# A change to a kernel

A Trainium2 kernel in Tile. Each change is traced through the code before it is run; then its result is given, and at the end why.

## The inputs

From the reference program:

~~~python
D_MODEL = 1024
BATCH = 1
SEQ = 1024
DEPTH = 2
SC_GROUPS = 8
SC_WIDTH = 512
SC_WIDTH_CONV = 3
CF_GROUPS = 8
CF_WIDTH = 512
CF_WIDTH_CONV = 31
EV_IN = 3 * SC_WIDTH + 2 * CF_WIDTH
EV_OUT_IN = SC_WIDTH + CF_WIDTH
LRU_HEADS = 8
LRU_WIDTH = 512
LRU_BLOCK = LRU_WIDTH // LRU_HEADS
LRU_CONV = 4
LRU_C = 8.0
DIL_PATTERNS = ((128, 1), (512, 4), (2048, 16))
N_DIL_GROUPS = len(DIL_PATTERNS)
DIL_HEADS = 4
DIL_HEAD_DIM = 64
DIL_OUT = DIL_HEADS * DIL_HEAD_DIM
DIL_QKV = N_DIL_GROUPS * DIL_OUT
ATTN_BLOCK = 128
OD_IN = 2 * LRU_WIDTH + 3 * DIL_QKV
OD_OUT_IN = LRU_WIDTH + DIL_OUT
D_FF = 2816
FFN_CONV = 3
N_EVEN = (DEPTH + 1) // 2
N_ODD = DEPTH // 2
EPS = 1e-6
kernel_name = "hybrid_conv_lru_dilated_trunk"
_drawn_inputs = setup_inputs
def setup_inputs(seed: int = 0) -> dict:
    key = jax.random.key(seed)
    ks = iter(jax.random.split(key, 40))
    f32 = jnp.float32
    def nrm(shape, fan_in):
        return jax.random.normal(next(ks), shape, f32) * (fan_in ** -0.5)
    def gain(shape):
        return 1.0 + 0.05 * jax.random.normal(next(ks), shape, f32)
    def bias(shape):
        return 0.01 * jax.random.normal(next(ks), shape, f32)
    u = jax.random.uniform(next(ks), (N_ODD, LRU_WIDTH), f32, minval=0.9, maxval=0.999)
    a0 = u ** (1.0 / LRU_C)
    lam = jnp.log(a0) - jnp.log1p(-a0)
    return {
        "x": jax.random.normal(next(ks), (BATCH, SEQ, D_MODEL), f32),
        "mix_norm_g": gain((DEPTH, D_MODEL)),
        "ffn_norm_g": gain((DEPTH, D_MODEL)),
        "ev_w_in": nrm((N_EVEN, D_MODEL, EV_IN), D_MODEL),
        "ev_sc_conv_w": nrm((N_EVEN, SC_WIDTH_CONV, SC_WIDTH), SC_WIDTH_CONV),
        "ev_cf_conv_w": nrm((N_EVEN, CF_WIDTH_CONV, CF_WIDTH), CF_WIDTH_CONV),
        "ev_cf_conv_b": bias((N_EVEN, CF_WIDTH)),
        "ev_cf_ln_g": gain((N_EVEN, CF_WIDTH)),
        "ev_cf_ln_b": bias((N_EVEN, CF_WIDTH)),
        "ev_w_out": nrm((N_EVEN, EV_OUT_IN, D_MODEL), EV_OUT_IN),
        "od_w_in": nrm((N_ODD, D_MODEL, OD_IN), D_MODEL),
        "od_lru_conv_w": nrm((N_ODD, LRU_CONV, LRU_WIDTH), LRU_CONV),
        "od_lru_conv_b": bias((N_ODD, LRU_WIDTH)),
        "od_lru_wa": nrm((N_ODD, LRU_HEADS, LRU_BLOCK, LRU_BLOCK), LRU_BLOCK),
        "od_lru_ba": bias((N_ODD, LRU_WIDTH)),
        "od_lru_wx": nrm((N_ODD, LRU_HEADS, LRU_BLOCK, LRU_BLOCK), LRU_BLOCK),
        "od_lru_bx": bias((N_ODD, LRU_WIDTH)),
        "od_lru_lam": lam,
        "od_q_norm_g": gain((N_ODD, DIL_HEAD_DIM)),
        "od_k_norm_g": gain((N_ODD, DIL_HEAD_DIM)),
        "od_w_out": nrm((N_ODD, OD_OUT_IN, D_MODEL), OD_OUT_IN),
        "ffn_w_gate": nrm((DEPTH, D_MODEL, D_FF), D_MODEL),
        "ffn_w_up": nrm((DEPTH, D_MODEL, D_FF), D_MODEL),
        "ffn_conv_w": nrm((DEPTH, FFN_CONV, D_FF), FFN_CONV),
        "ffn_conv_b": bias((DEPTH, D_FF)),
        "ffn_w_down": nrm((DEPTH, D_FF, D_MODEL), D_FF),
    }
def setup_inputs(seed=0):
    import zlib
    import numpy as np
    out = dict(_drawn_inputs(seed))
    spreads = {}
    factors = {'ev_cf_conv_b': 4.472,
     'ev_cf_ln_b': 8.0,
     'od_lru_conv_b': 2.811,
     'od_lru_ba': 64.0,
     'od_lru_bx': 55.104,
     'od_q_norm_g': 8.0,
     'od_k_norm_g': 8.0,
     'ffn_conv_b': 8.0}
    for name, (base, spread) in spreads.items():
        noise = np.random.default_rng([zlib.crc32(name.encode()), seed]).standard_normal(out[name].shape)
        drawn = base * np.exp(spread * noise) if base else spread * noise
        out[name] = __import__('jax').numpy.asarray(drawn.astype(out[name].dtype))
    for name, factor in factors.items():
        out[name] = (out[name] * factor).astype(out[name].dtype)
    return out
~~~

## The kernel

This version passes the check below. Parts that the changes do not touch are left out, as marked.

~~~python
import math
from contextlib import ExitStack
import numpy as np
import concourse.bass as bass
import concourse.tile as tile
from concourse import mybir
from concourse._compat import with_exitstack
F32 = mybir.dt.float32
F32R = mybir.dt.float32r
AF = mybir.ActivationFunctionType
ALU = mybir.AluOpType
AX = mybir.AxisListType
# ... lines 13 to 16 left out
KD = D // P
EPS = 1e-6
NEG = -1.0e30
DFF = 2816
NF = DFF // P
# ... lines 22 to 35 left out
U_F = (28, 28 + 66 + 26 + 6)
# ... lines 37 to 39 left out
NU = U_F[1] + 66
@with_exitstack
def trunk(ctx, tc, x, wpk, par, wgate, masks, ident, out):
    nc = tc.nc
    cpool = ctx.enter_context(tc.tile_pool(name="cpool", bufs=1))
    hpool = ctx.enter_context(tc.tile_pool(name="hpool", bufs=8))
    xpool = ctx.enter_context(tc.tile_pool(name="xpool", bufs=1))
    npool = ctx.enter_context(tc.tile_pool(name="npool", bufs=1))
    wpool = ctx.enter_context(tc.tile_pool(name="wpool", bufs=4))
    rpool = ctx.enter_context(tc.tile_pool(name="rpool", bufs=2))
    dpool = ctx.enter_context(tc.tile_pool(name="dpool", bufs=1, space=bass.MemoryType.DRAM))
# ... lines 51 to 56 left out
    def g_tile(dt=F32):
        return E["g"].tile([P, 1024], dt, tag="g", name=nm("g"))
    def x_tile(slot, a=4, b=512):
        return xpool.tile([P, a, b], F32, tag=f"x{slot}", name=nm("x"))
    class X:
# ... lines 62 to 68 left out
    def e_tile(dt=F32):
        return E["e"].tile([P, 1024], dt, tag="e", name=nm("e"))
    def mm_tile():
        return E["mm"].tile([P, 1024], F32, tag="mm", name=nm("mm"))
    def tr_tile(shape):
        return E["tr"](shape)
    def open_g(st):
        E["g"] = st.enter_context(tc.tile_pool(name=nm("gp"), bufs=8, reuse_waits="tile"))
    def open_e(st):
        E["e"] = st.enter_context(tc.tile_pool(name=nm("ep"), bufs=7, reuse_waits="tile"))
        E["t"] = lambda: e_tile()[:, 0:512]
    def t_tile():
        return E["t"]()
    def open_side(st):
        for key, bufs in (("hy", 2), ("r2", 2), ("tp", 2)):
            E[key] = st.enter_context(tc.tile_pool(name=nm(key + "p"), bufs=bufs, side="right", reuse_waits="tile"))
        E["t"] = lambda: E["tp"].tile([P, 512], F32, tag="tp", name=nm("tp"))
    def open_gate(st):
        for key, bufs in (("s", 6), ("ts", 4)):
            E[key] = st.enter_context(tc.tile_pool(name=nm(key + "p"), bufs=bufs, side="left", reuse_waits="tile"))
        open_tr(st, 2)
    def open_down(st):
        E["rd"] = st.enter_context(tc.tile_pool(name=nm("rdp"), bufs=8, side="left", reuse_waits="tile"))
        E["ud"] = st.enter_context(
            tc.tile_pool(name=nm("udp"), bufs=2, space=bass.MemoryType.PSUM, reuse_waits="tile"))
# ... lines 94 to 97 left out
        return wpool.tile([P, 4, 512], F32R, tag="w", name=nm("w"))
    def u_tile():
        return E["u"].tile([P, 512], F32, tag="u", name=nm("u"))
    def open_psum(st, mm_bufs, tr_bufs):
        E["mm"] = st.enter_context(
            tc.tile_pool(name=nm("mmp"), bufs=mm_bufs, space=bass.MemoryType.PSUM, reuse_waits="tile"))
        open_tr(st, tr_bufs)
    def open_tr(st, tr_bufs):
        trp = st.enter_context(
            tc.tile_pool(name=nm("trp"), bufs=tr_bufs, space=bass.MemoryType.PSUM, reuse_waits="tile"))
# ... lines 108 to 114 left out
    stw, ste = ExitStack(), ExitStack()
    stp = ExitStack()
    open_g(stw)
    open_e(ste)
    open_psum(stp, 3, 2)
    raws = {}
    def raw_tile():
        return rpool.tile([P, 1024], F32, tag="raw", name=nm("raw"))
    def fetch(u):
        raw = raw_tile()
# ... lines 125 to 130 left out
    def split(raw, alloc, parts=(slice(0, 1024),)):
# ... lines 132 to 137 left out
        raw = raws.pop(u) if u in raws else fetch(u)
        return split(raw, alloc, cuts) if u == U_EVIN else split(raw, alloc)
    xs = [X(2 * hf) for hf in range(2)]
# ... lines 141 to 161 left out
    xscr = [dpool.tile([2, P, KD, 512], F32, name=f"xscr{i}") for i in range(3)]
    fscr = [dpool.tile([NF // 2, 7, P, 512], F32, name=f"fscr{i}") for i in range(2)]
# ... lines 164 to 172 left out
    def mm(o, l, r, st, sp):
        nc.tensor.matmul(o, lhsT=l, rhs=r, start=st, stop=sp)
    def colvec(sm, nt, scale):
# ... lines 176 to 178 left out
        rs = cpool.tile([P, nt], F32, tag=f"rs{nt}", bufs=4, name=nm("rs"))
# ... lines 180 to 225 left out
    class Fast(Norm):
# ... lines 227 to 229 left out
        def tiles(self, name):
            if name not in self.op:
                a = {"T1": hy_tile, "T2": hw_tile, "T3": hw_tile}.get(name, h_tile)
# ... lines 233 to 239 left out
        def put1(self):
# ... lines 241 to 247 left out
            yield
# ... lines 249 to 252 left out
            yield
# ... lines 254 to 256 left out
            yield
# ... lines 258 to 261 left out
            yield
            for k in range(4):
                t4 = x0(4 + k)
                nc.vector.scalar_tensor_tensor(t4, t4, self.gain(4 + k), x1(k), ALU.mult, ALU.subtract)
                self.split("T4", k, t4)
            yield
# ... lines 268 to 288 left out
    def in_first(units, norm, hooks):
        pss, ws = [], []
        for hf in range(2):
            for i, u in enumerate(units):
# ... lines 293 to 295 left out
                in_part(pss[i], ws[i], norm.hT, hf, lambda k: hooks.get((hf, i, k), lambda: None)())
# ... lines 297 to 321 left out
    def r_tile():
        return g_tile(F32R)
    def spill(xs, n):
        def f(hf, c):
            nc.sync.dma_start(xscr[n][hf, :, c, :], xs[hf].c(c))
        return f
    def early_gate(layer, f, alloc=None):
        raw = fetch(U_F[layer] + 2 * f)
        return (raw,) + split(raw, alloc)
    class Weights:
        def __init__(self, u, early=None):
            self.made = {}
            if early is None:
                gate = fetch(u)
            else:
                gate, hi, lo = early
                for name, c in (("A11", slice(0, 512)), ("A12", slice(512, 1024))):
                    self.made[name] = (hi[:, c], lo[:, c])
            up = E["r2"].tile([P, 1024], F32, tag="r2", name=nm("r2"))
            nc.sync.dma_start(up, wpk[u + 1])
            self.s = {"A11": gate[:, 0:512], "A12": gate[:, 512:1024],
                      "A21": up[:, 0:512], "A22": up[:, 512:1024]}
        SUMS = {"S1": ("A21", "A22", ALU.add), "S2": ("S1", "A11", ALU.subtract),
                "S4": ("A12", "S2", ALU.subtract), "S3": ("A21", "A11", ALU.subtract)}
        def get(self, name):
            if name not in self.s:
                a, b, op = self.SUMS[name]
                self.s[name] = E["ts"].tile([P, 512], F32, tag="ts", name=nm("ts"))
                nc.vector.tensor_tensor(self.s[name], self.s[a], self.s[b], op)
            if name in self.made:
                return self.made.pop(name)
            w = E["s"].tile([P, 2, 512], F32R, tag="s", name=nm("s"))
            nc.scalar.copy(w[:, 0, :], self.s[name])
            nc.vector.tensor_sub(w[:, 1, :], self.s[name], w[:, 0, :].bitcast(F32))
            return w[:, 0, :], w[:, 1, :]
    def product(bank, w, b, first):
        (wh, wl), (bh, bl) = w, b
        for k in range(4):
            c = slice(k * P, (k + 1) * P)
            for j, (l, r) in enumerate(((wh[:, c], bh), (wh[:, c], bl), (wl[:, c], bh))):
                nc.tensor.matmul(bank, lhsT=l, rhs=r[:, k, :], start=first and k + j == 0,
                                 stop=k == 3 and j == 2, skip_group_check=True)
    def gate_up(layer, f, norm, w, slots):
        w, op = w or Weights(U_F[layer] + 2 * f), norm.op
        X, Y, Z = u_tile(), u_tile(), u_tile()
        lo, hi = slice(0, 512), slice(512, 1024)
        v, late = {}, []
        def evac(fn):
            late.append(fn) if f < 2 else fn()
        def flush():
            while late:
                late.pop(0)()
        def first():
            wa = x_tile(slots[0])
            v["g"], v["s5"], v["s1"] = wa[:, 0:2, :].rearrange("p a b -> p (a b)"), wa[:, 2, :], wa[:, 3, :]
            nc.scalar.copy(v["s1"], X)
        def gate():
            wb = x_tile(slots[1])
            v["t"], v["d"] = wb[:, 0:2, :].rearrange("p a b -> p (a b)"), wb[:, 2, :]
            g, t = v["g"], v["t"]
            nc.vector.tensor_mul(g, g, norm.br)
            nc.scalar.activation(t, g, AF.Identity, bias=pc(f"fb{layer}", f), scale=pc(f"fw{layer}", 44 + f))
            conv_rest(t, g, lambda i: pc(f"fw{layer}", 22 * i + f), 3)
            nc.scalar.activation(t, t, AF.Silu)
            nc.vector.tensor_mul(t, t, norm.br)
        product(X, w.get("A11"), op["B11"], True)
        evac(first)
        yield
        product(Y, w.get("A12"), op["B21"], True)
        evac(lambda: nc.vector.tensor_add(v["g"][:, lo], v["s1"], Y))
        yield
        product(Z, w.get("S1"), op["T1"], True)
        evac(lambda: nc.scalar.copy(v["s5"], Z))
        yield
        flush()
        s6 = v["s1"]
        product(X, w.get("S2"), op["T2"], False)
        nc.scalar.copy(s6, X)
        yield
        product(Z, w.get("S4"), op["B22"], False)
        nc.vector.tensor_add(v["g"][:, hi], s6, Z)
        if f >= 2:
            gate()
        yield
        s5 = v["s5"]
# ... lines 407 to 416 stand in the diff
            nc.vector.scalar_tensor_tensor(a[:, lo], X, -1.0, t[:, lo], ALU.mult, ALU.mult)
            nc.vector.tensor_add(d, a[:, lo], a[:, hi])
            nc.sync.dma_start(fs[0], a[:, hi])
            nc.sync.dma_start(fs[5], a[:, lo])
            for i in (2, 3, 4):
                nc.sync.dma_start(fs[i], d)
        else:
            nc.vector.tensor_mul(a[:, lo], t[:, lo], X)
            nc.vector.tensor_sub(d, a[:, lo], a[:, hi])
            nc.sync.dma_start(fs[1], a[:, hi])
            nc.sync.dma_start(fs[6], a[:, lo])
            nc.gpsimd.dma_start(fs[3], a[:, lo], accum_op=ALU.add)
            nc.gpsimd.dma_start(fs[5], a[:, lo], accum_op=ALU.add)
            nc.gpsimd.dma_start(fs[4], d, accum_op=ALU.add)
        yield
    def down(layer, xin, make, between):
        NK = NF // 2
        steps = [(l, k) for l in range(4) for k in range(NK)]
        kp, raw, ops = {}, {}, {}
        hk = {}
        def keep(k):
            if k not in kp:
                if k < 2:
                    hk[k] = h_tile().bitcast(F32)
                    kp[k] = hk[k][:, 0:2, :]
                else:
                    q = -(k // 2)
                    if q not in hk:
                        hk[q] = h_tile().bitcast(F32)
                    kp[k] = hk[q][:, 2 * (k % 2):2 * (k % 2) + 2, :]
            return kp[k]
        def load(i):
            l, k = steps[i]
            u = U_F[layer] + 44 + 2 * k
            fs = fscr[layer][k]
            def rd():
                return E["rd"].tile([P, 2, 512], F32, tag="rd", name=nm("rd"))
            def rr():
                return rpool.tile([P, 2, 512], F32, tag="raw", name=nm("raw"))
            def acts(j):
                b = hk[i][:, 2:4, :] if i < 2 else rr() if i < 4 else rd()
                nc.sync.dma_start(b, fs[j:j + 2].rearrange("s p c -> p s c"))
                return b
            if l == 0:
                w = keep(k)
                nc.sync.dma_start(w, wpk[u:u + 2, :, 0:512].rearrange("u p c -> p u c"))
                raw[i] = (w, acts(0))
            elif l == 1:
                w = rd()
                nc.sync.dma_start(w, wpk[u:u + 2, :, 512:1024].rearrange("u p c -> p u c"))
                raw[i] = (w, acts(2))
            elif l == 2:
                w = rd()
                nc.sync.dma_start(w[:, 0, :], wpk[u, :, 512:1024])
                raw[i] = (w, acts(5))
            else:
                w = rd()
                nc.sync.dma_start(w[:, 0, :], wpk[u + 1, :, 512:1024])
                nc.sync.dma_start(w[:, 1, :], fs[4])
                raw[i] = (w,)
        def operands(i):
            l, k = steps[i]
            r, kt = list(raw.pop(i)), kp[k]
            if l == 1:
                w = r[0]
                nc.vector.tensor_add(w[:, 0, :], w[:, 0, :], w[:, 1, :])
                nc.vector.tensor_sub(w[:, 1, :], w[:, 0, :], kt[:, 0, :])
                nc.vector.tensor_sub(kt[:, 1, :], w[:, 1, :], kt[:, 1, :])
            elif l == 2:
                nc.vector.tensor_sub(kt[:, 0, :], kt[:, 0, :], r[0][:, 0, :])
                r[0] = kt
            al = h_tile if i == 0 else hy_tile if i % 3 == 1 else hw_tile
            hi, lo = al(), al()
            for j, src in enumerate(r):
                c = slice(2 * j, 2 * j + 2)
                nc.scalar.copy(hi[:, c, :], src)
                nc.vector.tensor_sub(lo[:, c, :], src, hi[:, c, :].bitcast(F32))
            ops[i] = (hi, lo)
        LA, LO = 4, 2
        load(0)
        load(1)
        yield
        operands(0)
        for i in range(2, LA):
            load(i)
        yield
        xs, done = [X(2 * hf) for hf in range(2)], None
        for hf, h in ((1, 0), (0, 0), (0, 1), (1, 1)):
            for c in (4 * h, 4 * h + 2):
                nc.sync.dma_start(xs[hf].c(c, 2), xin[hf, :, c:c + 2, :])
        M = 4
        bx = [E["tr"]([P, 512]) if m < 2 else u_tile() for m in range(M)]
        bz = [u_tile() for _ in range(M)]
        def times(bank, o, w, b, first):
            hi, lo = o
            for m in range(M):
                c = slice(m * P, (m + 1) * P)
                for j, (l, r) in enumerate(((hi, hi), (hi, lo), (lo, hi))):
                    nc.tensor.matmul(bank[m], lhsT=l[:, w, c], rhs=r[:, b, :], start=first and j == 0,
                                     stop=j == 2, skip_group_check=True)
        def to_x(hf, c, bank, op=ALU.add):
            v = xs[hf].c(c)
            nc.vector.tensor_tensor(v, v, bank, op)
        operands(1)
        for i, (l, k) in enumerate(steps):
            if i + LA < len(steps):
                load(i + LA)
            if i + LO < len(steps):
# ... lines 525 to 531 stand in the diff
                px, pz = (lambda: times(bx, o, l % 2, 2 + l % 2, i == 0),
                          lambda: times(bz, o, 1 - l % 2, 3 - l % 2, k == 0 and l < 2))
                for f in (pz, px) if (l, k) == (2, NK - 1) else (px, pz):
                    f()
            if k < NK - 1:
                continue
            if l == 0:
                for m in range(M):
                    to_x(1, m, bx[m])
                for m in range(M):
                    to_x(1, m, bz[m])
            elif l == 1:
                for m in range(M):
                    to_x(0, m, bx[m])
                for m in range(M):
                    to_x(0, 4 + m, bz[m], ALU.subtract)
            elif l == 2:
# ... lines 549 to 558 stand in the diff
                for m in range(M):
                    done(1, m)
                for m in range(M):
# ... lines 562 to 573 stand in the diff
        (l0, h0), (l1, h1) = norm.xs[0].slots, norm.xs[1].slots
# ... lines 575 to 589 stand in the diff
                d = down(layer, xin, make, between)
                next(d)
            elif n == len(order) - 3:
                next(d)
        st2.close()
        st3 = ExitStack()
        open_down(st3)
        next(d)
        st3.close()
        st.close()
    def mixer0(xs, norm, hooks):
        hT = norm.hT
        us, taps, ptaps = [], [], []
        NPT = 9
        def cf_evac(j, pa, pg):
            sg, t = e_tile(), g_tile()
            nc.vector.tensor_mul(sg, norm.br, pg)
            nc.scalar.activation(sg, sg, AF.Sigmoid)
            nc.vector.tensor_mul(sg, sg, norm.br)
            nc.vector.tensor_mul(t, sg, pa)
            u = e_tile()
            nc.scalar.activation(u, t, AF.Identity, bias=pc("cfb", j), scale=pc("cfw", 4 * 30 + j))
            us.append(u)
            def dve(s):
                return lambda: nc.vector.scalar_tensor_tensor(
                    u[:, s:], t[:, :S - s], pc("cfw", 4 * (30 - s) + j), u[:, s:], ALU.mult, ALU.add)
            box = {}
            def pool(s):
                def f():
                    w = pc("cfw", 4 * (30 - s) + j)
                    if s == 1:
                        box["a"] = g_tile()
                        nc.vector.memset(box["a"][:, 0:1], 0.0)
                        nc.scalar.activation(box["a"][:, 1:], t[:, :S - 1], AF.Identity, scale=w)
                    else:
                        tmp = e_tile()
                        nc.scalar.activation(tmp[:, s:], t[:, :S - s], AF.Identity, scale=w)
                        nc.gpsimd.dma_start(box["a"][:, s:], tmp[:, s:], accum_op=ALU.add)
                return f
            ptaps.extend(pool(s) for s in range(1, NPT + 1))
            taps.extend(dve(s) for s in range(NPT + 1, 31))
            taps.append(lambda: nc.vector.tensor_add(u, u, box["a"]))
        def run(n, m):
            for _ in range(min(m, len(ptaps))):
                ptaps.pop(0)()
            for _ in range(min(n, len(taps))):
                taps.pop(0)()
        cf = [U_EVIN + i for i in range(8)]
        pa0, pg0, pa1 = in_first(cf[:3], norm, hooks)
        cf_evac(0, pa0, pg0)
        run(6, 3)
        pg1 = in_unit(cf[3], hT)
        cf_evac(1, pa1, pg1)
        run(6, 3)
        for j in (2, 3):
            pa = in_unit(cf[2 * j], hT)
            run(6, 3)
            pg = in_unit(cf[2 * j + 1], hT)
            cf_evac(j, pa, pg)
            run(6, 3)
        ysc = []
        for j in range(4):
            u = U_EVIN + 8 + 3 * j
            pcv = in_unit(u, hT)
            c = e_tile()
            nc.vector.tensor_mul(c, norm.br, pcv)
            nc.vector.tensor_mul(c, c, norm.br)
# ... lines 657 to 663 stand in the diff
            run(6, 3)
            pb = in_unit(u + 2, hT)
            nc.vector.tensor_mul(t, t, pb)
            ysc.append(split(t, r_tile))
            run(6, 3)
        run(1000, 1000)
        parts = [(ysc[k], load_w(U_EVOUT + k)) for k in range(4)]
        def out_sc(i):
            out_pair(xs, i // 4, i % 4, parts)
        def colsum(on, sm):
            ps = mm_tile()
            for hf in range(2):
                s = slice(hf * 512, (hf + 1) * 512)
                mm(ps[:, s], on, sm[:, s], True, True)
            return ps
        sm = e_tile()
        nc.gpsimd.tensor_add(sm, us[0], us[1])
        nc.gpsimd.tensor_add(sm, sm, us[2])
        nc.vector.tensor_add(sm, sm, us[3])
        out_sc(0)
        pm = colsum(one1, sm)
        sq = e_tile()
        for j in range(4):
            nc.vector.scalar_tensor_tensor(us[j], pm, -1.0 / 512.0, us[j], ALU.mult, ALU.add)
        for j in range(4):
            if j == 0:
                nc.scalar.activation(sq, us[j], AF.Square)
            else:
                s2 = e_tile()
                nc.scalar.activation(s2, us[j], AF.Square)
                nc.gpsimd.tensor_add(sq, sq, s2)
        for T in (1, 2, 3):
            out_sc(T)
        rs = colvec(sq, 8, 1.0 / 512.0)
        dg = e_tile()
        diag(dg, rs, 8)
        for T in (4, 5):
            out_sc(T)
        pr = colsum(one1, dg)
        vh, vl = rows4(), rows4()
        ycf = []
        for j in range(4):
            nc.vector.tensor_mul(us[j], us[j], pr)
            nc.scalar.activation(us[j], us[j], AF.Silu, bias=pc("lnb", j), scale=pc("lng", j))
            nc.scalar.copy(vh[j], us[j])
            nc.vector.tensor_sub(vl[j], us[j], vh[j].bitcast(F32))
            ycf.append((vh[j], vl[j]))
        for T in (6, 7):
            out_sc(T)
        return [(ycf[k], load_w(U_EVOUT + 4 + k)) for k in range(4)]
    def lru(norm):
        hT = norm.hT
        lam = parm[:, _C["lam"]:_C["lam"] + 4]
        sp = cpool.tile([P, 4], F32, name="sp")
        ab = cpool.tile([P, 4], F32, name="ab")
        z = cpool.tile([P, 4], F32, name="zz")
        z2 = cpool.tile([P, 4], F32, name="z2")
        nc.vector.scalar_tensor_tensor(ab, lam, -1.0, lam, ALU.mult, ALU.min)
# ... lines 722 to 733 left out
        nc.vector.tensor_scalar(sp, sp, 4.0, None, ALU.mult)
        graw = raw_tile()
        nc.sync.dma_start(graw, wgate)
        gh, gl = split(graw, lambda: e_tile(F32R))
        xca, ra = ([t[:, j, :] for t in (x_tile(i, 2, 1024), x_tile(i + 1, 2, 1024)) for j in range(2)] for i in (0, 2))
        def conv(j, px):
            xc = xca[j]
            xb = e_tile()
            nc.vector.tensor_mul(xb, norm.br, px)
            nc.scalar.activation(xc, xb, AF.Identity, bias=pc("lrb", j), scale=pc("lrw", 12 + j))
            conv_rest(xc, xb, lambda i: pc("lrw", 4 * i + j), 4)
            return xc, split(xc, lambda: e_tile(F32R))
        def gates(j, xc, xp):
            xh, xl = xp
            gts = []
            for gi, bn in ((0, "ba"), (1, "bx")):
                c = slice((4 * gi + j) * P, (4 * gi + j + 1) * P)
                gt = g_tile() if gi else ra[j]
                for hf in range(2):
                    s = slice(hf * 512, (hf + 1) * 512)
                    ps = tr_tile([P, 512])
                    mm(ps, gh[:, c], xh[:, s], True, False)
                    mm(ps, gh[:, c], xl[:, s], False, False)
                    mm(ps, gl[:, c], xh[:, s], False, True)
                    nc.scalar.activation(gt[:, s], ps, AF.Sigmoid, bias=pc(bn, j))
                gts.append(gt)
            r, ix = gts
            nc.gpsimd.tensor_mul(ix, ix, xc)
            nc.scalar.activation(r, r, AF.Tanh, scale=sp[:, j:j + 1])
            return r, ix, xc
        def recip(r, ix, rc):
            for q in range(4):
                s = slice(q * 256, (q + 1) * 256)
                nc.vector.tensor_scalar(rc[:, s], r[:, s], 1.0, None, ALU.add)
                nc.vector.reciprocal(rc[:, s], rc[:, s])
        def scan(r, ix, rc):
            nc.scalar.activation(r, r, AF.Sqrt)
            nc.vector.scalar_tensor_tensor(r, r, 2.0, rc, ALU.mult, ALU.mult)
            nc.gpsimd.tensor_mul(ix, ix, r)
            nc.vector.tensor_scalar(rc, rc, 2.0, -1.0, ALU.mult, ALU.add)
            nc.vector.tensor_tensor_scan(r, rc, ix, 0.0, ALU.mult, ALU.add)
            return r
        pxs = in_first([U_LRU + j for j in range(3)], norm,
                       {(1, 0, 4): lambda: norm.prep(1), (1, 1, 2): lambda: norm.spread(1)})
        cv = [conv(j, pxs[j]) for j in range(3)]
        cv.append(conv(3, in_unit(U_LRU + 3, hT)))
        conv_end = last_lo[0].ins
        ys, sts = [], []
        for j in range(4):
            sts.append(gates(j, *cv[j]))
            pg = in_unit(U_LRU + 4 + j, hT)
            y = g_tile()
            nc.vector.tensor_mul(y, norm.br, pg)
            nc.scalar.activation(y, y, AF.Gelu_apprx_tanh)
            ys.append(y)
        for j in range(4):
            with tc.issue_after(conv_end):
                recip(*sts[j])
        for j in range(4):
# ... lines 793 to 801 stand in the diff
        def small(shape, tag, bufs=4, dt=F32):
            return sp_.tile(shape, dt, tag=tag, bufs=bufs, name=nm(tag))
        def pt_tile(shape):
            return pT_.tile(shape, F32, tag="pt", name=nm("pt"))
        def project(g, which, consume):
            u = U_QKV + 6 * g + 2 * which
            ws = [load_w(u), load_w(u + 1)]
            later = defer.pop() if defer else None
            for tt in range(4):
                ps = pM.tile([P, 2, 256], F32, tag="pm", name=nm("pq"))
                for q in range(2):
                    T = 2 * tt + q
                    h = hT[T // 4]
                    o = (T % 4) * P
                    for k in range(KD):
                        wh, wl = ws[k // 4]
                        c = slice((k % 4) * 256, (k % 4 + 1) * 256)
                        hi, lo = h.hi(k)[:, o:o + P], h.lo(k)[:, o:o + P]
                        mm(ps[:, q, :], hi, wh[:, c], k == 0, False)
                        mm(ps[:, q, :], hi, wl[:, c], False, False)
                        mm(ps[:, q, :], lo, wh[:, c], False, k == KD - 1)
                    if q == 1:
                        if later:
                            later()
                        later = consume(tt, ps)
                    yield
            if later:
                defer.append(later)
        defer = []
        def undefer():
            while defer:
                defer.pop(0)()
        def rstd(T):
            return norm1.rs[T // 4][:, T % 4:T % 4 + 1]
        def scaled(tt, dv, ps):
            for q in range(2):
                nc.scalar.activation(dv[:, q, :], ps[:, q, :], AF.Identity, scale=rstd(2 * tt + q))
        def qk_proj(g, which, dst):
            d = DIL[g][1]
            gcol = qgs if which == 0 else pc("kg")
            def consume(tt, ps):
                hv = ps.rearrange("p a b -> p (a b)").rearrange("p (a b) -> p a b", b=DH)
                qn = small([P, 8, DH], "k2", 3)
                ss = small([P, 8], "ss")
                for q in range(2):
                    nc.scalar.activation(qn[:, 4 * q:4 * q + 4, :], hv[:, 4 * q:4 * q + 4, :], AF.Square,
                                         scale=rstd(2 * tt + q))
                nc.vector.tensor_reduce(ss, qn, AX.X, ALU.add)
                nc.gpsimd.tensor_scalar(ss, ss, 1.0 / DH, EPS, ALU.mult, ALU.add)
                nc.gpsimd.tensor_tensor(ss, ss, nhalf, ALU.pow)
                for q in range(2):
                    nc.vector.tensor_scalar(ss[:, 4 * q:4 * q + 4], ss[:, 4 * q:4 * q + 4], rstd(2 * tt + q),
                                            None, ALU.mult)
                nc.vector.tensor_mul(qn, hv, ss.unsqueeze(2).broadcast_to([P, 8, DH]))
                def turn():
                    qf = qn.rearrange("p a b -> p (a b)")
                    tp = pt_tile([P, 2, 2, P])
                    for pr in range(2):
                        for q in range(2):
# ... lines 861 to 868 left out
            yield from project(g, which, consume)
        def v_proj(g, dst):
# ... lines 871 to 880 left out
            yield from project(g, 2, consume)
# ... lines 882 to 894 left out
        def qkv(g, box):
            box["v"] = [g_tile(), g_tile()]
            box["k"], box["q"] = ([t[:, 0, :], t[:, 1, :]] for t in (x_tile(g % 2 * 2, 2, 1024), x_tile(g % 2 * 2 + 1, 2, 1024)))
            yield from v_proj(g, box["v"])
            yield from qk_proj(g, 1, box["k"])
            yield from qk_proj(g, 0, box["q"])
# ... lines 901 to 906 left out
        def attend(g, box, bi, consume):
# ... lines 908 to 910 left out
            def scores():
# ... lines 912 to 922 left out
                elif g == 2:
# ... lines 924 to 1000 left out
        def reload(hf, after):
            xs[hf] = X(2 - 2 * hf)
            for i, t in enumerate(xs[hf].t):
                nc.vector.tensor_copy(t[:, 0:4:2, 0:1].rearrange("p a b -> p (a b)"), after[:, 2 * i:2 * i + 2])
            for c in range(0, KD, 2):
                nc.sync.dma_start(xs[hf].c(c, 2), xscr[1][hf, :, c:c + 2, :])
        yh, yl = rows4(), rows4()
        for j in range(4):
            nc.scalar.copy(yh[j], ys[j])
            nc.vector.tensor_sub(yl[j], ys[j], yh[j].bitcast(F32))
# ... lines 1011 to 1016 left out
        at = {}
        def combine(bi, res):
# ... lines 1019 to 1029 left out
            nc.vector.tensor_reduce(M, z.rearrange("p g h -> p h g"), AX.X, ALU.add)
# ... lines 1031 to 1043 left out
                for c in range(2):
                    nc.tensor.transpose(tp[:, c, :], rg[:, 0, c * P:(c + 1) * P], idt)
                nc.scalar.copy(aq[:, 0:2, o], tp)
                nc.vector.tensor_sub(aq[:, 2:4, o], tp, aq[:, 0:2, o].bitcast(F32))
            return turn
        def out_lru(hf, c):
            ps = pM.tile([P, 512], F32, tag="pm", name=nm("pl"))
            t = slice(hf * 512, (hf + 1) * 512)
            cs = slice(c * P, (c + 1) * P)
            for i, ((ah, al), (wh, wl)) in enumerate(plru):
                mm(ps, wh[:, cs], ah[:, t], i == 0, False)
                mm(ps, wh[:, cs], al[:, t], False, False)
                mm(ps, wl[:, cs], ah[:, t], False, i == 3)
            nc.vector.tensor_add(xs[hf].c(c), xs[hf].c(c), ps)
        def out_att(q, cp):
            ps = pM.tile([P, 2, 256], F32, tag="pm", name=nm("pa"))
            for cc in range(2):
                cs = slice((2 * cp + cc) * P, (2 * cp + cc + 1) * P)
                for i, (wh, wl) in enumerate(patt):
                    mm(ps[:, cc, :], wh[:, cs], at[q][:, i, :], i == 0, False)
                    mm(ps[:, cc, :], wh[:, cs], at[q][:, 2 + i, :], False, False)
                    mm(ps[:, cc, :], wl[:, cs], at[q][:, i, :], False, i == 1)
            xv = xs[q // 2].c(2 * cp, 2)[:, :, (q % 2) * 256:(q % 2 + 1) * 256]
            nc.vector.tensor_add(xv, xv, ps)
        norm = Fast(3, xs)
        keep = spill(xs, 2)
        E["tr"] = pt_tile
        E["t"] = lambda: small([P, 512], "k2", 3)
        att = [attend(0, box[0], bi, combine) for bi in range(8)]
        nmx, tn = {}, {}
        fill = {0: [(out_lru, 0, c) for c in (0, 1)], 1: [(out_lru, 0, c) for c in (2, 3)],
                2: [(out_lru, 0, c) for c in (4, 5)], 3: [(out_lru, 0, 6)], 4: [(out_lru, 0, 7)],
                5: [(out_att, 0, c) for c in (0, 1)], 6: [(out_att, 0, c) for c in (2, 3)],
                7: [(out_att, 1, c) for c in (0, 1)], 8: [(out_att, 1, c) for c in (2, 3)],
                9: [(out_lru, 1, c) for c in range(8)]}
        for n in range(10):
            if n < 8:
                nmx[n] = att[n][0]()
                fetch_R(n)
            if n == 3:
                patt = [load_w(U_ODOUT + 4 + k, r_tile) for k in range(2)]
            if n == 8:
                reload(1, nmx[7])
            f = fill[n]
            if n == 9:
                norm.prep(0)
            for fn, *a in f[:1]:
                fn(*a)
            if 1 <= n <= 8:
                att[n - 1][1]()
            for fn, *a in f[1:]:
                fn(*a)
            if n in (7, 8):
                for c in range(4 * (n - 7), 4 * (n - 7) + 4):
                    keep(0, c)
                    norm.stat(0, c)
                    norm.put0(c)
            if 1 <= n <= 8:
# ... lines 1102 to 1108 stand in the diff
                    out_att(q, cp)
            if h == 0:
# ... lines 1111 to 1117 stand in the diff
            norm.put(hf, c)
    for c in range(KD):
        norm.stat(0, c)
    def second():
        norm.spread(0)
        for c in range(KD):
            norm.stat(1, c)
    parts = mixer0(xs, norm, {(0, 2, 4): lambda: norm.prep(0), (1, 0, 0): second,
                              (1, 1, 4): lambda: norm.prep(1), (1, 2, 2): lambda: norm.spread(1)})
    ste.close()
    st = ExitStack()
    open_side(st)
    norm2 = Fast(2, xs)
    keep = spill(xs, 0)
    for hf in range(2):
# ... lines 1133 to 1139 stand in the diff
                norm2.spread(0)
            for c in (2 * cp, 2 * cp + 1):
                keep(hf, c)
                if hf == 0:
                    norm2.stat(0, c)
                    norm2.put0(c)
    stp.close()
    stw.close()
    box = {}
    def to_mixer1(xs):
        n, keep = Plain(1, xs), spill(xs, 1)
        box["n"] = n
        def f(hf, c):
            keep(hf, c)
            n.stat(hf, c)
            n.put(hf, c)
        return f
# ... lines 1157 to 1163 stand in the diff
    open_e(ste)
# ... lines 1165 to 1179 stand in the diff
def _moving(w):
    return w.reshape(w.shape[0] // P, P, w.shape[1])
def _chan(v):
    v = v.reshape(-1, v.shape[-1] // P, P)
    return v.transpose(2, 0, 1).reshape(P, -1)
def _pack(a):
    ev = _stationary(a["ev_w_in"][0])
    units = []
    for j in range(4):
        units += [ev[12 + j], ev[16 + j]]
    for j in range(4):
        units += [ev[4 + j], ev[8 + j], ev[j]]
    units += list(_moving(a["ev_w_out"][0]))
    def ffn(l):
        g, u = _stationary(a["ffn_w_gate"][l]), _stationary(a["ffn_w_up"][l])
        r = []
        for f in range(NF):
            r += [g[f], u[f]]
        return r + list(_moving(a["ffn_w_down"][l]))
    units += ffn(0)
    w = a["od_w_in"][0]
    units += list(_stationary(w[:, :1024]))
    for g in range(3):
        for which in range(3):
            c0 = 1024 + 768 * which + 256 * g
            m = w[:, c0:c0 + 256].reshape(2, 4, P, 256).transpose(0, 2, 1, 3).reshape(2, P, 1024)
            units += list(m)
    units += list(_moving(a["od_w_out"][0]))
    units += ffn(1)
    wpk = np.stack(units)
    par = np.concatenate(
        [_chan(a["mix_norm_g"]), _chan(a["ffn_norm_g"]), _chan(a["ev_sc_conv_w"][0]), _chan(a["ev_cf_conv_w"][0]), _chan(a["ev_cf_conv_b"]),
         _chan(a["ev_cf_ln_g"]), _chan(a["ev_cf_ln_b"]), _chan(a["od_lru_conv_w"][0]),
         _chan(a["od_lru_conv_b"]), _chan(a["od_lru_ba"]), _chan(a["od_lru_bx"]), _chan(a["od_lru_lam"]),
         np.tile(a["od_q_norm_g"][0], 2)[:, None], np.tile(a["od_k_norm_g"][0], 2)[:, None],
         _chan(a["ffn_conv_w"][0]), _chan(a["ffn_conv_b"][0:1]),
         _chan(a["ffn_conv_w"][1]), _chan(a["ffn_conv_b"][1:2])], axis=1)
    wg = np.zeros((P, 2, 4, P), np.float32)
    for i, n in enumerate(("od_lru_wa", "od_lru_wx")):
        for h in range(8):
            j, hh = h // 2, h % 2
            wg[hh * 64:(hh + 1) * 64, i, j, hh * 64:(hh + 1) * 64] = a[n][0, h]
    wg = wg.reshape(P, 1024)
    q = np.arange(P)[:, None]
    k = np.arange(P)[None, :]
    m = np.zeros((P, 3, P), np.float32)
    m[:, 0] = np.where(k >= q, 0.0, NEG)
    m[:, 1] = np.where(k <= q, 0.0, NEG)
    m[:, 2] = np.where((k <= q) & (k // 64 == q // 64), 0.0, NEG)
    x = a["x"][0].reshape(2, 512, KD, P).transpose(0, 3, 2, 1)
    return {"x": x, "wpk": wpk, "par": par, "wgate": wg, "masks": m,
            "ident": np.eye(P, dtype=np.float32)}
def kernel(**inputs):
    import concourse.bacc as _bacc
    from concourse.bass_utils import run_bass_kernel_spmd as _run
    packed = _pack({k: np.asarray(v) for k, v in inputs.items()})
    nc = _bacc.Bacc("TRN2", target_bir_lowering=False, num_devices=1)
    arrays, args = {}, []
# ... lines 1238 to 1246 left out
~~~

## The check

Each version is built for the chip and then run in the instruction-level simulator with its race detector on. The run must end, and the outputs must be finite and agree with the reference within bounds. A version can fail by a data race, a semaphore race, a deadlock, NaN or inf, wrong values, a read of memory that it has not written, or a refusal by the build. The simulator fills memory that was never written with NaN and refuses most reads of bytes that still belong to an earlier tile. Tile gives a tile its slot at its first write; tiles of one tag take their slots in the order in which the code first writes them, while other ready work may be reordered; a deadlock over slots is found when the kernel is built.

## Change 1, to the kernel above

~~~diff
--- before.py
+++ after.py
@@ -407,10 +407,11 @@
         product(X, w.get("S3"), op["T3"], False)
         nc.vector.tensor_add(s5, s5, X)
         yield
+        product(X, w.get("A22"), op["T4"], False)
         if f < 2:
+            yield
             gate()
         a, t, d = v["g"], v["t"], v["d"]
-        product(X, w.get("A22"), op["T4"], False)
         fs = fscr[layer][f // 2]
         nc.vector.tensor_mul(a[:, hi], t[:, hi], s5)
         if f % 2 == 0:
@@ -525,7 +526,9 @@
                 operands(i + LO)
             o = ops.pop(i)
             if l == 3:
-                if k == 3:
+                if k < 8:
+                    done(0, k)
+                elif k == 9:
                     between(done)
                 times(bz, o, 0, 1, k == 0)
             else:
@@ -549,10 +552,8 @@
                 done = make(xs)
                 for m in range(M):
                     to_x(0, m, bz[m], ALU.subtract)
-                    done(0, m)
                 for m in range(M):
                     to_x(0, 4 + m, bx[m])
-                    done(0, 4 + m)
                 for m in range(M):
                     to_x(1, 4 + m, bx[m])
             else:
@@ -562,12 +563,11 @@
                     to_x(1, 4 + m, bz[m], ALU.subtract)
                     done(1, 4 + m)
         yield
-    def ffn(layer, norm, xin, make, between, st, early):
+    def ffn(layer, norm, xin, make, between, st, w):
         st2 = ExitStack()
         E["u"] = st.enter_context(
             tc.tile_pool(name=nm("up"), bufs=6, space=bass.MemoryType.PSUM, reuse_waits="tile"))
         open_gate(st2)
-        w = [Weights(U_F[layer] + 2 * f, early[f]) for f in range(2)]
         more = norm.put1()
         next(more)
         next(more)
@@ -575,15 +575,16 @@
         slots = (h1, h0), (l0, l1)
         gen = {f: gate_up(layer, f, norm, w[f] if f < 2 else None, slots[f % 2]) for f in range(NF)}
         order = [0, 0, 1, 1, 0, 1, 0, 0, 0, 1, 0, 1, 1]
-        for f in range(2, NF):
+        order += [0, 2, 1, 1] + [2] * 5
+        for f in range(3, NF):
             order += [f, f - 1] + [f] * 5
         order.append(NF - 1)
         for n, f in enumerate(order):
             if n in (5, 7, 9):
                 next(more)
-            elif n == 8:
+            elif n == 11:
                 norm.prep(1)
-            elif n == 10:
+            elif n == 12:
                 norm.spread(1)
             next(gen[f])
             if n == len(order) - 6:
@@ -657,7 +658,7 @@
             run(6, 3)
             px = in_unit(u + 1, hT)
             nc.vector.tensor_mul(c, c, px)
-            t = e_tile()
+            t = g_tile()
             nc.scalar.activation(t, c, AF.Identity, scale=pc("scw", 8 + j))
             conv_rest(t, c, lambda i: pc("scw", 4 * i + j), 3)
             nc.vector.tensor_mul(t, t, norm.br)
@@ -793,9 +794,10 @@
             hs = scan(*sts[j])
             nc.gpsimd.tensor_mul(ys[j], ys[j], hs)
         return ys
-    def attention(ys, norm1, st):
+    def attention(ys, norm1, st, side):
         hT = norm1.hT
-        sp_ = st.enter_context(tc.tile_pool(name="attsb", bufs=2, reuse_waits="tile"))
+        sts = ExitStack()
+        sp_ = sts.enter_context(tc.tile_pool(name="attsb", bufs=2, reuse_waits="tile"))
         pS = st.enter_context(tc.tile_pool(name="pS", bufs=2, space=bass.MemoryType.PSUM, reuse_waits="tile"))
         pT_ = st.enter_context(tc.tile_pool(name="pT", bufs=2, space=bass.MemoryType.PSUM, reuse_waits="tile"))
         pM = st.enter_context(tc.tile_pool(name="pM", bufs=2, space=bass.MemoryType.PSUM, reuse_waits="tile"))
@@ -1102,7 +1104,9 @@
                 tn[n - 1] = att[n - 1][2]()
             if 2 <= n <= 9:
                 tn[n - 2]()
-        early = [early_gate(1, f) for f in range(2)]
+        sts.close()
+        open_side(side)
+        w = [Weights(U_F[1] + 2 * f, early_gate(1, f)) for f in range(2)]
         for h in (0, 2):
             for q in (2, 3):
                 for cp in (h, h + 1):
@@ -1111,7 +1115,7 @@
                 norm.spread(0)
             for c in range(2 * h, 2 * h + 4):
                 keep(1, c)
-        return norm, early
+        return norm, w
     norm = Plain(0, xs)
     for hf in range(2):
         for c in range(KD):
@@ -1133,7 +1137,7 @@
         for cp in range(4):
             out_pair(xs, hf, cp, parts)
             if (hf, cp) == (0, 1):
-                early = [early_gate(0, f, r_tile) for f in range(2)]
+                w = [Weights(U_F[0] + 2 * f, early_gate(0, f, r_tile)) for f in range(2)]
             elif (hf, cp) == (1, 1):
                 norm2.prep(0)
             elif (hf, cp) == (1, 2):
@@ -1157,7 +1161,7 @@
     def between0(done):
         box["n"].prep(0)
         box["n"].spread(0)
-    ffn(0, norm2, xscr[0], to_mixer1, between0, st, early)
+    ffn(0, norm2, xscr[0], to_mixer1, between0, st, w)
     norm = box["n"]
     stw, ste = ExitStack(), ExitStack()
     open_g(stw)
@@ -1165,15 +1169,13 @@
     open_psum(ste, 3, 2)
     ys = lru(norm)
     ste.close()
-    st = ExitStack()
-    norm, early = attention(ys, norm, st)
-    st.close()
+    stp, st = ExitStack(), ExitStack()
+    norm, w = attention(ys, norm, stp, st)
+    stp.close()
     stw.close()
     def to_out(xs):
         return lambda hf, c: nc.sync.dma_start(out[hf, :, c, :], xs[hf].c(c))
-    st = ExitStack()
-    open_side(st)
-    ffn(1, norm, xscr[2], to_out, lambda done: None, st, early)
+    ffn(1, norm, xscr[2], to_out, lambda done: None, st, w)
 def _stationary(w):
     k, n = w.shape
     return w.reshape(k // P, P, n // P, P).transpose(2, 1, 0, 3).reshape(n // P, P, k)
~~~

### Trace

1. The hunks in order.
- H1, `gate_up`: `product(X, A22, T4)` moves above `if f < 2`, and a `yield` is added before `gate()` for f<2. It touches PSUM tag "u", `x_tile` slots and the generator step count.
- H2, `down`, l==3: `done(0,k)` is called for k<8, and `between(done)` moves from k==3 to k==9.
- H3: the `done(0,m)` and `done(0,4+m)` calls leave the l==2 epilogue.
- H4: `ffn` takes `w`, so the `Weights` for f=0,1 (pool "r2", bufs 2) are built by the caller.
- H5: a new `order`; `prep(1)` moves from n=8 to n=11 and `spread(1)` from n=10 to n=12.
- H6: `t` in the mixer0 short conv moves from tag "e" (7 slots) to tag "g" (8 slots).
- H7: `attsb` goes on its own stack `sts`.
- H8: `sts.close()`, `open_side(side)` and `Weights` come before the last `out_att` loop.
- H9: `attention` returns `w`.
- H10: layer 0 `Weights` are built at (hf,cp)==(0,1).
- H11, H12: call sites; `stp` and `st` are split.

2. H1/H5, step counts. A generator has yields after A11, A12, S1, S2, S4, S3 and a final one, which is 7. For f<2 it now has 8. The first list has thirteen entries: 0 at n=0,1,4,6,7,8,10 (7 times) and 1 at n=2,3,5,9,11,12 (5 times plus none elsewhere, so recount).

3. The recount: `[0,0,1,1,0,1,0,0,0,1,0,1,1]` has 0 at n=0,1,4,6,7,8,10 (7) and 1 at n=2,3,5,9,11,12 (6). The old code gave gen 1 its seventh step in `[2,1,...]`. The old gen 0 ran `gate()` at n=10, directly after `spread(1)` at n==10, which matches. The new `[0,2,1,1]` gives gen 0 step 8 at n=13, gen 2 step 1 at n=14, and gen 1 steps 7 and 8 at n=15 and 16. Gen 2 gets 1+5 steps, plus a seventh in `[3,2,...]`. No generator is exhausted and none is left short.

4. `norm.br` timing. `spread(1)` is at n=12 and is emitted before `next`. The first `gate()` is gen 0 step 8 at n=13, gen 1's is at n=16, and gen 2's is at step 5, n=20. Every read of `br` follows the write. The `next(more)` points 5, 7 and 9 are unchanged, and A22/T4 for f=0 is still emitted at n=10.

5. PSUM "u" has 6 slots, three per generator. X0, Y0, X1, Y1, Z0 and Z1 fill them by n=5. X2 is first written at n=14. By then Y0 and Z0 were last read at the flush (n=6) and S4 (n=7), and X0 is read at n=13. A slot is therefore freed by code emitted earlier. Y2 (n=17) and Z2 (n=18) follow the release of all of f=0 and f=1 at n=16. X now sits accumulated for longer, with no `start=True` in its bank, because live tiles do not share banks. No cycle forms here.

6. x slots. f=0 uses (h1,h0) and f=1 uses (l0,l1). Gen 2's `first()` at n=14 takes h1. The f=0 `wa` readers (`a`, the DMAs to `fs`) are all emitted at n=13. Gen 1's `gate()` takes l1 at n=16, and gen 0's takes h0 at n=13, after `prep(1)`. The `fscr[0]` plain writes from f=0 (n=13) precede the accumulates from f=1 (n=16). Order holds.

7. Pool "r2", bufs 2. up0 is last read by `get("A22")` at n=10, and up2 is created at n=14. up1 is last read at n=15, and up3 comes at n=22. In `Weights.__init__` with `early`, only `E["r2"]` is used. `open_side(st)` precedes the (0,1) point in layer 0. `E["s"]` and `E["ts"]` are looked up lazily in `get`, after `open_gate`. These close.

8. H2/H3. NK=11, so k runs 0..10. `done = make(xs)` stays in the l==2 epilogue, before l==3. `done(0,0..7)` covers all eight chunks, whose last `to_x(0,·)` is in the l==2 epilogue. `between` at k=9 follows all the `stat(0,c)` calls and precedes the k=10 epilogue. In layer 1, `done(0,k)` is the output DMA of finished data. The values are intact.

9. H6, tag "g" with 8 slots of [P,1024]. The question is whether the live count exceeds 8. `split(t, r_tile)` allocates hi and lo through `r_tile` = `g_tile(F32R)`; the body of `split` is left out, but it returns a pair and `ysc[k]` is used as one. These pairs are read only in `out_sc`, after the whole j loop:
`parts = [(ysc[k], load_w(U_EVOUT + k)) for k in range(4)]`.
By trip:
- j=0: t0, hi0, lo0, with t0 freed after the split, leaves 2 held.
- j=1 leaves 4 held and j=2 leaves 6 held.
- j=3: t3 makes 7 and hi3 makes 8. lo3 needs a ninth slot.

By analogy with the printed pattern `tensor_sub(lo, src, hi)`, the write of lo3 reads t3 and hi3, so t3 cannot be released before lo3 has a slot. The six earlier tiles are released only after all of `out_sc(0..7)`. The body of `out_pair` is left out, but each call takes all four parts, including lo3, so hi0..lo2 stay held by matmuls that accumulate over ysc[3]. The cf tiles (`t`, `box["a"]`) only add pressure until the taps drain. In the passing code t3 lived in "e", and the eight ysc tiles filled "g" exactly, consistent with bufs=8. Now nine are required. The write of lo3 waits for a slot, and every slot holder waits on an instruction that needs lo3. This is a slot deadlock on every schedule, found at build.

10. A check on the release of hi0. Its last reader is in `out_sc(7)`. TensorE matmuls start in program order per the Trainium skill, "TensorE: Matmul & The Clock Gate". Even with the scheduler free to reorder, freeing hi0 would need all eight `out_sc` groups open at once without their j=3 parts. The "mm" pool has 3 buffers, and those that `out_sc` takes are released only after a group completes with lo3. The cycle remains.

11. H7/H8, remaining place. After `sts.close()`, `E["t"]` is rebound by `open_side` to "tp". `out_att` uses `pM`, `at`, `patt` and `xs`. The allocation of `at[q]` is left out, so whether it lives in `attsb` is not shown. The side pools (right side) now coexist with the g pool, as they already do in layer 0, once `attsb` is closed. The total cannot be formed. Any fault here comes later in the program than mixer0.

12. Weighing. The ffn reordering, the `down` changes and the early `Weights` close on printed lines. The move of `t` to tag "g" needs nine live tiles in an eight-slot pool at j=3 of mixer0, and is certain on every schedule. An SBUF space or pool-scope refusal from H8 is possible but unshown. The forecast is a deadlock over "g" slots, reported when the kernel is built.

Verdict before the run: it deadlocks (chance of passing: 7 in 100).

### Result

The version deadlocked.

~~~text
DeadlockException: Deadlock detected!
Tile w_197_1902 (needed by I-1903, InstTensorCopy from kernel.py::134) is waiting for a slot of tag 'w' of pool 'wpool' (bufs=4); all of that tag's slots are held by w_167_1608, w_169_1613, w_171_1618, w_173_1623.
Tile g_165_1603 (needed by I-1605, InstTensorTensor from kernel.py::135) is waiting for a slot of tag 'g' of pool 'gp_1' (bufs=8); all of that tag's slots are held by g_113_998, g_114_999, g_135_1219, g_136_1220, g_151_1422, g_152_1423, g_160_1542, g_164_1602.
Tile raw_200_1910 (needed by I-1911, InstDMACopy from kernel.py::125) is waiting for a slot of tag 'raw' of pool 'rpool' (bufs=2); all of that tag's slots are held by raw_196_1900, raw_198_1905.
Tile mm_183_1726 (needed by I-1727, InstMatmult from kernel.py::174) is waiting for a slot of tag 'mm' of pool 'mmp_3' (bufs=3); all of that tag's slots are held by mm_175_1630, mm_181_1674, mm_182_1700.
If the tiles on a line above must be live at the same time, raise bufs= for their tag or give some of them another tag.
  line 1245, in kernel: with tile.TileContext(nc, schedule_with_timeline_sim=True) as tc:
~~~

## Trying a fix

Step 9 found this: g_165_1603 (I-1605) is lo3. The eight holders on its line are three pairs from g_113_998 to g_152_1423, then t3 (g_160_1542) and hi3 (g_164_1602). H6's `t = g_tile()` is the fault; `t` needs an "e" slot again, leaving "g" for `ysc`.

~~~diff
--- before.py
+++ after.py
@@ -659,5 +659,5 @@
             px = in_unit(u + 1, hT)
             nc.vector.tensor_mul(c, c, px)
-            t = g_tile()
+            t = e_tile()
             nc.scalar.activation(t, c, AF.Identity, scale=pc("scw", 8 + j))
             conv_rest(t, c, lambda i: pc("scw", 4 * i + j), 3)
~~~

With `t` in "e", the four `ysc` pairs need eight "g" slots, which is the pool's count, and mixer0 uses both tags as the passing kernel does. The rest of the change stays. What the deadlock may have hidden is the side pools opened inside `attention`, an `at` tile if it lives in the closed `attsb`, or the later `done(0, k)` calls in `down`. The printed lines show no fault there, so a pass is likely. Chance of passing: 84 in 100.

The patched version passed the check.

The pass confirms that returning `t` to tag "e" cures the fault, and that no second fault hid behind it for the check; the patched version was not run on a chip. It gives up H6 wholly, on the first trips too, and keeps the other hunks, none of which a run tested alone. Naming hi3 and lo3 rests on the left-out body of `split`.

## Why change 1 failed

The deciding rule is the slot count: `open_g` gives tag "g" `bufs=8` in the code, and tiles that must be live together have to fit in it. Before the change `t` came from `e_tile()`, so the four pairs kept by `ysc.append(split(t, r_tile))` filled the eight slots exactly.

On a chip. The build stops while the instructions are being ordered, so no program exists and nothing reaches a chip.

The trace in hindsight. Step 9 decided it, and the deadlock message bore out its count. Step 2 is false in "5 times plus none elsewhere": generator 1 appears 6 times, as step 3 corrects.

Steps 9 and 10 rested on the left-out bodies of `split` and `out_pair`. The waiting InstTensorTensor and the three held "mm" slots agree with that reading. Step 11 rested on the unseen allocation of `at[q]` and an unformed space total. The patched version keeps every hunk but H6, so that doubt brought no refusal from the check, and the reorderings of steps 3 to 8 passed together with the rest.

To carry over. When a temporary tile moves to another pool tag, count the live tiles of that tag at the point where the most are held, here the last loop trip, including results kept until after the loop and the input that stays held while its outputs are first written, and compare the count with `bufs`.
